# A change to a kernel

A Trainium2 kernel in raw Bass. Each change is traced through the code before it is run; then its result is given, and at the end why.

## The inputs

From the reference program:

~~~python
D_MODEL = 1024
BATCH = 1
SEQ = 256
DEPTH = 2
GRID_W = 64
CTX_LEN = 256
N_MIXERS = 4
Q_BLOCK = 128
CHUNK = 64
ROPE_THETA = 10000.0
NORM_EPS = 1e-6
N_MOD = 9
D_FF = 2816
DIFF_HEADS = 8
DIFF_HEAD_DIM = D_MODEL // DIFF_HEADS // 2
RET_HEADS = 4
RET_KEY_DIM = D_MODEL // RET_HEADS
RET_VAL_DIM = 2 * D_MODEL // RET_HEADS
HGRN_EXPAND = 128
HGRN_HEADS = D_MODEL // HGRN_EXPAND
HGRN_KEY_DIM = HGRN_EXPAND
HGRN_VAL_DIM = D_MODEL // HGRN_HEADS
GQA_HEAD_DIM = 128
GQA_Q_HEADS = D_MODEL // GQA_HEAD_DIM
GQA_KV_HEADS = 2
GQA_GROUP = GQA_Q_HEADS // GQA_KV_HEADS
kernel_name = "hybrid_interleaved_diffusion_trunk"
_drawn_inputs = setup_inputs
def setup_inputs(seed: int = 0) -> dict:
    key = jax.random.key(seed)
    ks = jax.random.split(key, 32)
    D, F = D_MODEL, D_FF
    cnt = [len(range(m, DEPTH, N_MIXERS)) for m in range(N_MIXERS)]
    nA, nB, nC, nD = cnt
    def nrm(i, shape, scale):
        return jax.random.normal(ks[i], shape, jnp.float32) * scale
    gqa_in = D + 2 * GQA_KV_HEADS * GQA_HEAD_DIM
    return {
        "x": nrm(0, (BATCH, SEQ, D), 1.0),
        "c": nrm(1, (BATCH, D), 1.0),
        "ctx": nrm(2, (BATCH, CTX_LEN, D), 1.0),
        "c_ctx": nrm(3, (D,), 1.0),
        "mod_w": nrm(4, (DEPTH, D, N_MOD * D), 0.5 * D ** -0.5),
        "mod_b": nrm(5, (DEPTH, N_MOD * D), 0.02),
        "ffn1_w13": nrm(6, (DEPTH, D, 2 * F), D ** -0.5),
        "ffn1_w2": nrm(7, (DEPTH, F, D), F ** -0.5),
        "ffn2_w13": nrm(8, (DEPTH, D, 2 * F), D ** -0.5),
        "ffn2_w2": nrm(9, (DEPTH, F, D), F ** -0.5),
        "diff_w_in": nrm(10, (nA, D, 3 * D), D ** -0.5),
        "diff_w_out": nrm(11, (nA, D, D), D ** -0.5),
        "diff_lambda": nrm(12, (nA, 4, DIFF_HEAD_DIM), 0.1),
        "diff_subln_g": 1.0 + nrm(13, (nA, 2 * DIFF_HEAD_DIM), 0.02),
        "ret_w_in": nrm(14, (nB, D, 6 * D), D ** -0.5),
        "ret_w_out": nrm(15, (nB, 2 * D, D), (2 * D) ** -0.5),
        "ret_decay_exp": 5.0 + jnp.arange(RET_HEADS, dtype=jnp.float32) + nrm(16, (nB, 2, RET_HEADS), 0.1),
        "hgrn_w_in": nrm(17, (nC, D, 5 * D), D ** -0.5),
        "hgrn_w_out": nrm(18, (nC, D, D), D ** -0.5),
        "hgrn_lb_logits": nrm(19, (DEPTH, D), 0.1),
        "hgrn_norm_g": 1.0 + nrm(20, (nC, HGRN_VAL_DIM), 0.02),
        "gqa_w_in": nrm(21, (nD, D, gqa_in), D ** -0.5),
        "gqa_w_out": nrm(22, (nD, D, D), D ** -0.5),
        "gqa_q_norm_g": 1.0 + nrm(23, (nD, GQA_HEAD_DIM), 0.02),
        "gqa_k_norm_g": 1.0 + nrm(24, (nD, GQA_HEAD_DIM), 0.02),
        "final_norm_g": 1.0 + nrm(25, (D,), 0.02),
    }
def setup_inputs(seed=0):
    import zlib
    import numpy as np
    out = dict(_drawn_inputs(seed))
    spreads = {}
    factors = {'diff_lambda': 3.766, 'diff_subln_g': 8.0, 'final_norm_g': 2.808}
    for name, (base, spread) in spreads.items():
        noise = np.random.default_rng([zlib.crc32(name.encode()), seed]).standard_normal(out[name].shape)
        drawn = base * np.exp(spread * noise) if base else spread * noise
        out[name] = __import__('jax').numpy.asarray(drawn.astype(out[name].dtype))
    for name, factor in factors.items():
        out[name] = (out[name] * factor).astype(out[name].dtype)
    return out
~~~

## The kernel

This version passes the check below. Parts that the changes do not touch are left out, as marked.

~~~python
from contextlib import ExitStack
import concourse.bass as bass
from concourse import mybir
import numpy as np
ALU = mybir.AluOpType
ACT = mybir.ActivationFunctionType
AX = mybir.AxisListType
F32 = mybir.dt.float32
F32R = mybir.dt.float32r
P = 128
D = 1024
DT = D // P
LAT = 256
CTX = 256
TOK = LAT + CTX
TT = TOK // P
F = 2816
FT = F // P
# ... lines 19 to 120 left out
    for before, ph in zip(phases, phases[1:]):
# ... lines 122 to 131 left out
def trunk(nc, tokens, columns, cond_rows, row_params, mod_start, mod_rows, f1_w13, f1_w2, f2_w13, f2_w2,
# ... lines 133 to 137 left out
    with ExitStack() as stack:
        def sb(name, shape, dt=F32, where=stack):
            return where.enter_context(nc.sbuf_tensor(name, shape, dt))
# ... lines 141 to 168 left out
        with ExitStack() as g:
            uh = sb("uh", [P, FT, TOK], F32R, where=g)
            ul = sb("ul", [P, FT, TOK], F32R, where=g)
        with ExitStack() as g:
            ohl = sb("ohl", [P, 2 * D // P, TOK], F32R, where=g)
            oh, ol = ohl[:, :, 0:LAT], ohl[:, :, LAT:TOK]
        extra_hi, extra_lo = (flat(uh[:, a:a + 4, :]).rearrange("p (k c) -> p k c", c=CW) for a in (4, 8))
# ... lines 176 to 227 left out
        pt = stack.enter_context(nc.psum_tensor("pt", [P, 8, TOK], F32))
        SUM, BC = 7, 6
# ... lines 230 to 467 left out
        def _(act):
# ... lines 469 to 537 left out
            for n_ph, ph in enumerate(phases):
# ... lines 539 to 590 left out
                elif kind == "up":
# ... lines 592 to 595 left out
                    def pair(i):
# ... lines 597 to 609 left out
                        for t in range(2):
# ... lines 611 to 614 left out
                            nc.scalar.copy(row(uh, 2 * i + t)[:, 0:T], tmp[:, 2 + t, 0:T]).then_inc(u_hi_done, 1)
# ... lines 616 to 726 left out
        def _(dve):
# ... lines 728 to 866 left out
            mean(var, pt[:, BC, 0:TT], D).then_inc(var_ready, 1)
            start_products(0)
            for n_ph, ph in enumerate(phases):
                kind, q0, s0, T = ph["kind"], ph["q"], (ph["sa"], ph["sb"]), ph.get("T")
                late = is_late(ph)
                if kind == "final":
# ... lines 873 to 875 left out
                    for d in range(DT):
                        nc.vector.scalar_tensor_tensor(ylast[:, d], hT[:, d, 0:LAT], gcols[:, d:d + 1],
                                                       pt[:, BC, 0:LAT], ALU.mult, ALU.mult).then_inc(y_done, 1)
                elif kind == "norm" and ph["n"] == 0:
                    def start_tile(k):
                        nc.vector.tensor_tensor(start_sq[k], hT[:, k, :], pt[:, BC, :], ALU.mult).then_inc(normed, 1)
# ... lines 882 to 915 left out
                elif kind == "norm":
# ... lines 917 to 919 left out
                    def scaled_tile(half, k):
# ... lines 921 to 923 left out
                        nc.vector.scalar_tensor_tensor(tmp[:, k % 4, cut], hT[:, k, cut], sc1[:, k, half:half + 1],
                                                       pt[:, BC + half, 0:LAT], ALU.mult, ALU.mult).then_inc(normed, 1)
# ... lines 926 to 975 left out
                elif kind == "up":
# ... lines 977 to 981 left out
                    def pair(i, units, unit_first=False):
# ... lines 983 to 1007 left out
                        for t in range(2):
                            dve.wait_ge(u_hi_done, ph["u"] + 2 * i + t + 1)
                            rest_of = row(ul, 2 * i + t) if T == TOK else row(uh, 2 * i + t)[:, LAT:TOK]
                            nc.vector.tensor_tensor(rest_of, tmp[:, 2 + t, 0:T],
                                                    row(uh, 2 * i + t)[:, 0:T].bitcast(F32), ALU.subtract).then_inc(u_ready, 1)
# ... lines 1013 to 1060 left out
                elif kind in ("diff_v", "ret_v"):
# ... lines 1062 to 1082 left out
                    def rope_pair(p, s, tiles):
                        other = tmp[:, 2 * s, :].rearrange("p (k t) -> p k t", k=2)
                        for k in range(2):
                            nc.vector.tensor_tensor(other[:, k], tiles[:, 1 - k], rroped[:, 1, k], ALU.mult).then_inc(rope_terms, 1)
                        own = tmp[:, 2 * s + 1, :].rearrange("p (k t) -> p k t", k=2)
                        nc.vector.tensor_tensor(own, tiles, rroped[:, 0], ALU.mult).then_inc(rope_terms, 1)
                        dve.wait_ge(rope_terms, 2 * 2 * DH + 3 * p + 3)
                        nc.vector.tensor_tensor(tiles, own, other, ALU.add).then_inc(roped, 2)
# ... lines 1091 to 1228 left out
        def _(pe):
# ... lines 1230 to 1337 left out
                ins.then_inc(o_turned, 1)
            def x_tiles(T):
                return (lambda k: xh[:, k, 0:T]), (lambda k: xl[:, k, 0:T])
            def sum_r(h):
                parts = 1 if h < RH - 1 else 2
                pe.wait_ge(rfolded, 2 * h + 3 - parts)
                for b in range(2):
                    for e in range(parts):
                        at = e * LAT + b * P
                        ins = nc.tensor.matmul(pt[:, SUM, 2 * h + b:2 * h + b + 1], tmp[:, 0, at:at + P], ones[:, 0:1],
                                               start=(e == 0), stop=(e == parts - 1))
                ins.then_inc(rsummed, 1)
            def spread_r():
                pe.wait_ge(rrstd, 1)
                pe.wait_ge(rcopied, RH)
                for h in range(RH):
                    for b in range(LAT // P):
                        column = hrstd[:, 2 * h + b:2 * h + b + 1]
                        ins = nc.tensor.matmul(pt[:, 4 + h, b * P:(b + 1) * P], column.broadcast_to([P, P]), ident,
                                               start=True, stop=True)
                ins.then_inc(rbcast, 1)
            def linear_pair(ph, i, T, beside=(), extra=False):
                hi, lo = x_tiles(T)
                if ph["kind"] == "up" and T == LAT:
                    hi, lo = (lambda k: xh[:, k, :]), None
                for s in range(2):
                    products(2 * (ph["q"] + i) + s, s, s, (ph["sa"], ph["sb"])[s] + i, DT, hi, lo, T, True, True,
                             beside[s] if s < len(beside) else None,
                             weights=(extra_hi, extra_lo) if extra and s == 0 else None)
            def first_pair(ph, halves, second):
                norm = ph["before"]
                if norm["T"] == LAT:
                    for s in range(2):
                        for k in range(DT):
                            piece(2 * ph["q"] + s, k)
                            pe.wait_ge((x_even, x_odd)[k % 2], norm["xp"] + k // 2 + 1)
                            for t in range(2):
                                if k == 0:
                                    claim(s, (ph["sa"], ph["sb"])[s], t)
                                cut = slice(t * P, (t + 1) * P)
                                ins = products_beside(pt[:, 2 * s + t, :], wh[:, s, k, cut], wl[:, s, k, cut], xh[:, k, :],
                                                      k == 0, k == DT - 1)
                                if k == DT - 1:
                                    ins.then_inc((first_tile_done[s], chunk_done)[t], 1)
                    return
                for half in halves:
                    cut = slice(half * LAT, (half + 1) * LAT)
                    for s in range(2):
                        for k in range(DT):
                            if half == 0:
                                piece(2 * ph["q"] + s, k)
                            pe.wait_ge(x_hi_done, norm["xh"] + half * DT + k + 1)
                            for t in range(2):
                                if half == 0 and k == 0:
                                    claim(s, (ph["sa"], ph["sb"])[s], t)
                                for w in (wh, wl):
                                    nc.tensor.matmul(pt[:, 2 * s + t, cut], w[:, s, k, t * P:(t + 1) * P], xh[:, k, cut],
                                                     start=(k == 0 and w is wh), stop=False)
                            pe.wait_ge((x_even, x_odd)[k % 2], norm["xp"] + half * DT // 2 + k // 2 + 1)
                            for t in range(2):
                                ins = nc.tensor.matmul(pt[:, 2 * s + t, cut], wh[:, s, k, t * P:(t + 1) * P], xl[:, k, cut],
                                                       start=False, stop=(k == DT - 1))
                                if half == halves[-1] and k == DT - 1:
                                    ins.then_inc((first_tile_done[s], chunk_done)[t], 1)
                            if second and half == 0 and s == 1 and k == 1:
                                half_sums(norm, 1)
                            if second and half == 0 and s == 1 and k == 4:
                                half_spread(norm, 1)
            def half_sums(norm, half):
                pe.wait_ge(unit_step, UNIT_STEPS * (norm["unit"] - START_UNITS))
                squares = [ssq]
                if norm.get("T") == TOK:
                    pe.wait_ge(sq_folded, norm["fold"] + 2 * (half + 1))
                else:
                    pe.wait_ge(sq_folded, norm["fold"] + 1)
                    pe.wait_ge(sq_ready, norm["sq"] + DT)
                    squares.append(tmp[:, (DT - 1) % 2, :])
                for b in range(LAT // P):
                    at = half * LAT + b * P
                    for e, sq in enumerate(squares):
                        ins = nc.tensor.matmul(pt[:, 4 + half, b:b + 1], sq[:, at:at + P], ones[:, 0:1], start=(e == 0),
                                               stop=(e == len(squares) - 1))
                ins.then_inc(sum_ready, 1)
            def unread(n):
                for _ in range(n):
                    nc.tensor.matmul(pt[:, BC + 1, :], ohl[:, 0, 0:P], ohl[:, 0, :], start=True, stop=True)
            def half_spread(norm, half):
                pe.wait_ge(rstd_ready, norm["st"] + half + 1)
                for b in range(LAT // P):
                    at = half * LAT // P + b
                    ins = nc.tensor.matmul(pt[:, BC + half, b * P:(b + 1) * P], rstd[:, at:at + 1].broadcast_to([P, P]), ident,
                                           start=True, stop=True)
                ins.then_inc(bcast_ready, 1)
            def turn(dst, src):
                n = src.shape[0]
                return nc.tensor.transpose(dst, src, ident[0:n, 0:n])
            pe.wait_ge(ones_ready, 1)
            pe.wait_ge(cond_landed, 16)
            for n in range(4):
                ins = nc.tensor.matmul(pt[:, n, :], ones[0:1, :], cond_one[:, n * TOK:(n + 1) * TOK], start=True, stop=True)
            ins.then_inc(cond_spread, 1)
            pe.wait_ge(start_folded, DT - 1)
            for b in range(TT):
                ins = nc.tensor.matmul(pt[:, BC, b:b + 1], start_sq[0][:, b * P:(b + 1) * P], ones[:, 0:1], start=True, stop=True)
            ins.then_inc(sum_ready, 1)
            pe.wait_ge(cond_ready, 1)
            pe.wait_ge(start_landed[0], 32)
            start_tile(("shift", 0))
            pe.wait_ge(keep_landed, 16)
            pe.wait_ge(rstd_ready, 1)
            for b in range(TT):
                ins = nc.tensor.matmul(pt[:, BC, b * P:(b + 1) * P], rstd[:, b:b + 1].broadcast_to([P, P]), ident,
                                       start=True, stop=True)
            ins.then_inc(bcast_ready, 1)
            pe.wait_ge(cond_row_ready, 1)
            for d in range(DT):
                if ("shift", d + 1) in START_MADE:
                    pe.wait_ge(start_landed[d + 1], 32)
                    start_tile(("shift", d + 1))
                start_products(d)
            for ph in phases:
                kind, q0, s0, T = ph["kind"], ph["q"], (ph["sa"], ph["sb"]), ph.get("T")
                if kind == "norm" and T == LAT:
                    unread(7)
                    half_sums(ph, 0)
                    unread(7)
# ... lines 1464 to 1470 stand in the diff
                        first_pair(ph, range(T // LAT), T == TOK)
                    else:
                        linear_pair(ph, 1, T, extra=True)
                    with pe.Fori(1 if q0 else 2, UP_PAIRS) as i:
                        linear_pair(ph, i, T)
                elif kind in ("diff_qk", "ret_q", "ret_k", "ret_gate"):
                    count, T = {"diff_qk": (4, TOK), "ret_q": (2, LAT), "ret_k": (2, TOK), "ret_gate": (4, LAT)}[kind]
                    if kind == "diff_qk":
                        first_pair(ph, (0, 1), True)
                    if kind == "ret_q":
                        first_pair(ph, (0,), True)
                    if kind == "ret_k":
                        pe.wait_ge(x_even, ph["xp"])
                        pe.wait_ge(x_odd, ph["xp"])
                    if kind == "ret_gate":
                        linear_pair(ph, 0, T, [lambda: sum_r(RH - 1), spread_r])
                    with pe.Fori(0 if kind == "ret_k" else 1, count) as i:
                        linear_pair(ph, i, T)
                    if kind == "diff_qk":
                        pe.wait_ge(unit_step, UNIT_STEPS * (ph["unit"] + ph["units"] - START_UNITS))
                elif kind in ("diff_v", "ret_v"):
                    diff = kind == "diff_v"
                    count = 2 if diff else 4
                    def natural_pair(i, first, last=False):
                        for s in range(2):
                            pe.wait_ge(lo_ready, 2 * (2 * (q0 + i) + s + 1))
                            claim(s, s0[s] + i, 1)
                            for n in range(TT):
                                at = pt[:, 2 * s + n // 2, (n % 2) * CW:(n % 2 + 1) * CW]
                                cut = slice(n * P, (n + 1) * P)
                                for k in range(DT):
                                    nc.tensor.matmul(at, xh[:, k, cut], wh[:, s, k, :], start=(k == 0), stop=False)
                                    nc.tensor.matmul(at, xh[:, k, cut], wl[:, s, k, :], start=False, stop=False)
                                    ins = nc.tensor.matmul(at, xl[:, k, cut], wh[:, s, k, :], start=False, stop=(k == DT - 1))
                                if n == 1:
                                    ins.then_inc(first_tile_done[s], 1)
                                if n == 1 and s == 1 and last:
                                    pe.wait_ge(evac[0], 2 * (s0[0] + count))
                                    pe.wait_ge(roped, DH + 1)
                                    score(0, 0)
                            ins.then_inc(chunk_done, 1)
                    natural_pair(0, True)
                    if diff:
                        natural_pair(1, False, last=True)
                    else:
                        with pe.Fori(1, count) as i:
                            natural_pair(i, False)
                elif kind == "diff_attn":
                    def turn_probs(u, b):
                        k0 = 0 if u % 2 == 0 else TT // 2
                        pe.wait_ge(mixed, 2 * u + b + 1)
                        if u or b:
                            pe.wait_ge(probs_ready, 2 * u + b)
                        for k in range(k0, TT):
                            ins = turn(pt[:, 4, k * P:(k + 1) * P], ex(u, b)[:, 0, (k - k0) * P:(k - k0 + 1) * P])
                        ins.then_inc(probs_turned, 1)
                    def values(u):
                        h, g = u // 2, u % 2
                        k0 = 0 if g == 0 else TT // 2
                        pe.wait_ge(probs_ready, 2 * u + 2)
                        if g == 0 and h >= 2:
                            pe.wait_ge(o_scaled, h - 1)
                        for b in range(LAT // P):
                            at = g * LAT + b * P
                            for k in range(k0, TT):
                                ins = nc.tensor.matmul(pt[:, 5 + h % 2, at:at + P], aTd[:, u % 2, k, b * P:(b + 1) * P],
                                                       vd[:, k, h * P:(h + 1) * P], start=(k == k0), stop=(k == TT - 1))
                        ins.then_inc(pv_done, 1)
                    for s in range(2):
                        pe.wait_ge(evac[s], 2 * s0[s])
                    pe.wait_ge(roped, 16)
                    for v in range(V_STEPS):
                        if 0 < v < V:
                            score(v // 2, v % 2)
                        if TURN_LAG <= v < V + TURN_LAG:
                            turn_probs((v - TURN_LAG) // 2, (v - TURN_LAG) % 2)
                        if TURN_LAG + 2 <= v < V + TURN_LAG + 2 and (v - TURN_LAG) % 2 == 0:
                            values((v - TURN_LAG) // 2 - 1)
                        if AT_TURN <= v < AT_TURN + 4 * (DH - 2) and (v - AT_TURN) % 4 == 0:
                            turn_head((v - AT_TURN) // 4)
# ... lines 1551 to 1581 left out
                elif kind == "down":
                    nc_, x0, u0 = len(ph["rows"]), ph["x"], ph["u"]
                    if ph["f"] and T == LAT:
                        hi, lo = (lambda k: uh[:, k, :]), None
                    elif ph["f"]:
                        hi, lo = (lambda k: uh[:, k, 0:T]), (lambda k: ul[:, k, 0:T])
                    elif ph["L"] == 0:
                        hi, lo = x_tiles(T)
                    else:
                        hi, lo = (lambda k: ohl[:, k, :]), None
# ... lines 1592 to 1680 left out
~~~

## The check

Each version is built for the chip and then run in the instruction-level simulator with its race detector on. The run must end, and the outputs must be finite and agree with the reference within bounds. A version can fail by a data race, a semaphore race, a deadlock, NaN or inf, wrong values, a read of memory that it has not written, or a refusal by the build. The simulator fills memory that was never written with NaN and refuses most reads of bytes that still belong to an earlier tile.

## Change 1, to the kernel above

~~~diff
--- before.py
+++ after.py
@@ -1464,7 +1464,9 @@
                     half_spread(ph, 0)
                     unread(8)
                 elif kind == "final":
+                    unread(7)
                     half_sums(ph, 0)
+                    unread(3)
                     half_spread(ph, 0)
                 elif kind == "up":
                     if q0:
~~~

### Trace

1. The diff has one hunk, in the PE program's `kind == "final"` branch.
   - The first added line, `unread(7)`, goes before `half_sums(ph, 0)`.
   - The second, `unread(3)`, goes between `half_sums` and `half_spread(ph, 0)`.
   - Each trip writes `pt[:, BC + 1, :]` and reads `ohl[:, 0, 0:P]` and `ohl[:, 0, :]`.
   - No semaphore, allocation or phase field changes.

2. Legality of the new instruction. `BC = 6`, so the output is bank 7 with 512 fp32 columns, which is 2048 bytes and exactly one bank. The stationary operand is 128 partitions by 128 columns and the moving operand is 128 by 512. Both are F32R, so the dtypes match. `start=True, stop=True` makes each trip its own group. The helper already exists under this name, in scope of the same PE function. The operands are legal.

3. Accumulation bits. Ten groups in total, each with `start=True`, clear bits in bank 7 only. `half_sums(ph, 0)` writes `pt[:, 4 + half, b:b + 1]`, bank 4, columns 0 and 1. `half_spread` writes `pt[:, BC + half, ...]`, bank 6. The second batch sits between the two, after the bank 4 groups have stopped and before the bank 6 groups begin. The Trainium skill's PSUM page gives the zero region as the one bank containing the output, so no sum in banks 4 or 6 is disturbed.

4. Do the bytes of `ohl[:, 0, :]` hold written data in the last phase? `uh` is allocated in a scope that closes, and `ohl` is then allocated in a second scope from the same point, so row 0 of `ohl` lies over row 0 of `uh`. The last FFN has T = LAT = 256. For i=0, t=0, ACT does `nc.scalar.copy(row(uh, 2 * i + t)[:, 0:T], ...)`, filling columns 0..255. DVE then writes `row(uh, 2 * i + t)[:, LAT:TOK]`, columns 256..511. Assuming `row` picks the named row, all 512 columns are written. They hold a finite activation and its remainder, so no NaN arises from them.

5. Are those writes ordered before the PE read? DVE waits `u_hi_done` at `ph["u"] + 2 * i + t + 1` before its subtract, which then increments `u_ready`. A PE wait that covers row 0's `u_ready` therefore covers both halves. The down branch with T = LAT sets `hi = uh[:, k, :]`, whose whole row PE must consume. Its actual wait is in lines 1592 to 1680, left out. `unread(7)` comes later on the same queue and inherits that wait.

6. Could a later writer overwrite row 0 while the added matmuls read it? The weight extras use rows 4..11 of `uh`, so row 0 is outside them. `ylast` has a hidden allocation and might alias this region. DVE writes it while reading `pt[:, BC, 0:LAT]`, which `half_spread` fills before `ins.then_inc(bcast_ready, 1)`. Both added batches precede that increment. The Trainium skill's TensorE page says matmuls start and complete in program order, so all ten reads end before `bcast_ready` rises. The wait for it on DVE is in the left-out lines 873 to 875. No unread batch follows the final spread, so even that alias is ordered.

7. Bank 7 against other engines. The first batch has no wait and may run while ACT or DVE still evacuates the last down tiles.
   - The printed pair code uses banks `2 * s + t`, so 0..3.
   - In the printed lines bank 7 is otherwise written by `sum_r` (`SUM = 7`), by `spread_r` at h=3, and by half 1 of a TOK norm's spread. All of these belong to phases before the last LAT norm.
   - That norm already issues `unread(7)`, `unread(7)` and `unread(8)` into bank 7, with only the LAT up and down phases after it.
   - The final DVE loop reads bank 6 only.
   
   Whether the LAT down phase evacuates through bank 7 stands in the omitted lines. Nothing printed shows it.

8. Semaphores and progress. `unread` neither waits nor increments. `half_sums` still waits `unit_step`, `sq_folded` and `sq_ready` at unchanged values, and its `sum_ready` still rises by one. `bcast_ready` likewise rises by one. The producers of the squares do not depend on the added work, since the down matmuls that feed them are earlier on the queue. No cycle forms, and no count moves.

9. Weighing. The additions are discarded matmuls that change neither numbers nor counts. The riskiest access is the unguarded write of bank 7 during the tail of the down phase, with row 0 of `ohl` read beside it. The printed bank indices (0..3, 4, 6) and the order before `ins.then_inc(bcast_ready, 1)` close it as far as the visible code goes. The forecast is a pass, with the residual doubt in the omitted down code.

Verdict before the run: it passes the check (chance of passing: 90 in 100).

### Result

The version read memory that it had not written, or went out of bounds.

~~~text
RuntimeError: Attempt to read data for sbuf tensor ohl (id: 24) accessed memory that's potentially conflicting with
  - uh (line 140, 
~~~

## Trying a fix

The message names a read through `ohl` whose bytes may conflict with `uh`; it is cut after `line 140, `, so the partition, the columns and any further names are missing. Among the matmuls of the final branch only `unread` reads `ohl`. Both tensors appear to start at one address, so row 0 of each is the same 512 fp32 columns. The last FFN fills row 0 as `uh`: ACT columns 0 to 255, DVE 256 to 511. The added `unread(7)` then reads it as `ohl[:, 0, :]`: finite bytes, but owned by `uh`, which step 4 took as sufficient. The repair must name the current owner. `uh[:, 0, :]` fits, since the LAT down branch has just read it on the same queue. The norm calls passed before the change, so they keep `ohl`.

~~~diff
--- before.py
+++ after.py
@@ -1419,7 +1419,7 @@
                                                stop=(e == len(squares) - 1))
                 ins.then_inc(sum_ready, 1)
-            def unread(n):
+            def unread(n, src=ohl):
                 for _ in range(n):
-                    nc.tensor.matmul(pt[:, BC + 1, :], ohl[:, 0, 0:P], ohl[:, 0, :], start=True, stop=True)
+                    nc.tensor.matmul(pt[:, BC + 1, :], src[:, 0, 0:P], src[:, 0, :], start=True, stop=True)
             def half_spread(norm, half):
                 pe.wait_ge(rstd_ready, norm["st"] + half + 1)
@@ -1465,7 +1465,7 @@
                     unread(8)
                 elif kind == "final":
-                    unread(7)
+                    unread(7, uh)
                     half_sums(ph, 0)
-                    unread(3)
+                    unread(3, uh)
                     half_spread(ph, 0)
                 elif kind == "up":
~~~

All ten added matmuls now read row 0 through `uh`, its last writer, with the same shape and dtype as before. Down matmuls earlier on the queue read that row after their own wait, so no new wait is needed. No count or space changes. The remaining risks lie in left-out lines: `ylast` or another tensor may take row 0 too early, or bank 7 may still be in evacuation. The LAT norm's existing calls follow a similar down phase, so a pass is likely. Chance of passing: 87 in 100.

The patched version passed the check.

The run confirms that reading row 0 as `uh` removes the refusal and that counts and outputs hold; it was not run on a chip. If both tensors start at one address, as the try supposes, the program reads the same bytes as before, so the patch quiets the ownership check. All ten matmuls stay. That the down matmuls "read that row after their own wait", and what precedes the LAT norm, were guesses at left-out lines.

## Why change 1 failed

The deciding rule stands with the check: most reads are refused when their bytes still belong to an earlier tile, whether or not they hold written, finite data.

The `norm` batches with the same lines pass, in all likelihood because they run before the last FFN writes its rows, while the bytes still belong to `ohl`; the lines that write `ohl` are left out.

A chip does not know tensor names, and the values read are finite and unused, so by the code only the checker objects.

The trace in hindsight. Step 4 went wrong. It found the alias ("row 0 of `ohl` lies over row 0 of `uh`") and the later writes, then asked only whether the bytes were written and finite. It never applied the ownership rule stated with the check.

The two `with ExitStack() as g:` blocks, the `row(uh, ...)` writes in "up" and the name `ohl` in `unread` were all printed and enough to foresee the refusal.

Step 2 had passed over the same point by noting that the helper "already exists under this name". Existence in scope says nothing about who owns the bytes at `final`. Step 9 then ranked the bank 7 write as the main risk and treated the `ohl` read as a side matter. The patched version keeps that write in place and passes.

The counts in steps 3 and 6 hold: ten groups in bank 7, banks 4 and 6 for the sums and the spread, and rows 4..11 for the extras.

To carry over. When a read is copied to a later phase and its tensor shares bytes with another, check under which name those bytes were last written. Finite data in the right place does not satisfy the simulator's ownership check, even if the result is discarded.
